# A change to a kernel

A Trainium2 kernel in raw Bass. Each change is traced through the code before it is run; then its result is given, and at the end why.

## The inputs

From the reference program:

~~~python
D_MODEL = 2048
BATCH = 1
SEQ = 256
DEPTH = 1
GRID_W = 64
CTX_LEN = 256
N_MIXERS = 3
N_MOD = 6
EPS = 1e-6
NEG_INF = -1e30
D_FF = 5632
FFN_CONV = 3
CHUNK = 128
A_WIDTH = 2 * D_MODEL
A_GROUPS = 16
NA_HEADS = 16
NA_HEAD_DIM = D_MODEL // NA_HEADS
NA_KH_MAX = 8
NA_KW = 16
RNN_WIDTH = D_MODEL
RNN_HEADS = 16
RNN_HEAD_DIM = RNN_WIDTH // RNN_HEADS
RNN_CONV = 4
RG_C = 8.0
N_A_LAYERS = (DEPTH + N_MIXERS - 1) // N_MIXERS
N_B_LAYERS = (DEPTH + N_MIXERS - 2) // N_MIXERS
N_C_LAYERS = (DEPTH + N_MIXERS - 3) // N_MIXERS
DEPTH_2 = 2
CHUNK_2 = 64
N_META = 16
ROPE_THETA = 500000.0
NORM_EPS = 1e-5
N_A_LAYERS_2 = DEPTH_2 // 2
N_B_LAYERS_2 = DEPTH_2 - N_A_LAYERS_2
A_HEADS = 8
A_HEAD_DIM = D_MODEL // (2 * A_HEADS)
A_ROT = A_HEAD_DIM // 4
A_QBLOCK = 128
B_HEAD_DIM = 64
B_Q_HEADS = D_MODEL // B_HEAD_DIM
B_KV_HEADS = 4
B_GROUP = B_Q_HEADS // B_KV_HEADS
B_ROT = B_HEAD_DIM // 4
WINDOW = 128
WINDOW_CHUNKS = WINDOW // CHUNK_2
_drawn_inputs = setup_inputs
def setup_inputs(seed=0):
    out = dict(first_inputs(seed))
    for name, value in second_inputs(seed + 1).items():
        if name != "x":
            out[name + "_2"] = value
    return out
def setup_inputs(seed=0):
    import zlib
    import numpy as np
    out = dict(_drawn_inputs(seed))
    spreads = {}
    factors = {'ffn_conv_b': 3.44,
     'a_norm_2': 3.418,
     'a_lambda_q2_2': 3.05,
     'a_subln_2': 6.989,
     'kv_norm_2': 8.0,
     'b_norm_2': 8.0,
     'b_sinks_2': 8.0,
     'final_norm_2': 2.751}
    for name, (base, spread) in spreads.items():
        noise = np.random.default_rng([zlib.crc32(name.encode()), seed]).standard_normal(out[name].shape)
        drawn = base * np.exp(spread * noise) if base else spread * noise
        out[name] = jnp.asarray(drawn.astype(out[name].dtype))
    for name, factor in factors.items():
        out[name] = (out[name] * factor).astype(out[name].dtype)
    return out
~~~

## The kernel

This version passes the check below. Parts that the changes do not touch are left out, as marked.

~~~python
from contextlib import ExitStack
import concourse.bass as bass
from concourse import mybir
F32 = mybir.dt.float32
F32R = mybir.dt.float32r
ALU = mybir.AluOpType
ACT = mybir.ActivationFunctionType
AX = mybir.AxisListType
P = 128
D = 2048
T = 256
NM = 16
L = T + NM
KT = D // P
EPS1, EPS2 = 1e-6, 1e-5
# ... lines 16 to 26 left out
G_IN = 8
G_OUT = G_IN + 16
G_FFN = []
# ... lines 30 to 49 left out
def due(t, step, items=True, before=True):
# ... lines 51 to 57 left out
KB = 1024
BASE = 16512
O_RAW, O_HI, O_LO = BASE, BASE + 32 * KB, BASE + 48 * KB
O_XT = BASE + 64 * KB
O_V = BASE + 98 * KB
O_W = BASE + 130 * KB
O_ACC = BASE + 164 * KB
O_H = BASE + 180 * KB
O_ADA = BASE + 196 * KB
# ... lines 67 to 73 stand in the diff
def tiles_at(t, first):
    return range(6) if t == first else range(2 * t - 4, 2 * t - 2) if 4 < t < 10 else ()
class Own:
    def __init__(self, eng, sem, base=0):
        self.eng, self.sem, self.base, self.n = eng, sem, base, 0
    def __call__(self, ins):
        self.n += 1
        ins.then_inc(self.sem, 1)
        self.eng.wait_ge(self.sem, self.base + self.n)
def units_before(G):
    return 8 * G - 64
def program(nc, a, out):
    with ExitStack() as ctx:
        sems = {}
        def sem(name):
            if name not in sems:
                sems[name] = ctx.enter_context(nc.semaphore(name))
            return sems[name]
        def place(name, shape, off, dt=F32):
            return nc.alloc_sbuf_tensor_at(name, shape, dt, offset=off)
# ... lines 94 to 97 left out
        xth = place("xth", [P, KT, T], O_XT, F32R)
        xtl = place("xtl", [P, KT, T], O_XT + 17408, F32R)
        xmh = place("xmh", [P, KT, L], O_XT, F32R)
# ... lines 101 to 105 left out
        us = place("us", [P, 2, 512], O_H + 4 * KB)
        utmp = place("utmp", [P, 512], O_H + 8 * KB)
        gvb = place("gvb", [P, 512], O_H + 10 * KB)
        wsr = place("wsr", [P, 2, 128], O_H + 12 * KB)
        wsc = place("wsc", [P, 2, 2, 128], O_H + 13 * KB)
        acc = place("acc", [P, 2, D], O_ACC)
        ada = place("ada", [P, 2, 1024], O_ADA)
# ... lines 113 to 119 stand in the diff
        sg = place("sg", [P, 4, T], O_W + 4 * KB)
        yv = place("yv", [P, 4, T], O_W + 8 * KB)
        hs = place("hs", [P, 4, T], O_W + 12 * KB)
        ntmp = place("ntmp", [P, 2, L], O_V + 16 * KB)
        dg = place("dg", [P, 3, P], O_V + 21 * KB)
        junk = place("junk", [P, D], O_V + 24 * KB)
        bcast = place("bcast", [P, D], O_W + 24 * KB)
# ... lines 127 to 149 left out
        bxh = place("bxh", [P, KT, T], O_W, F32R)
# ... lines 151 to 172 left out
        gb2 = place("gb2", [P, 2, 512], O_V + 28 * KB)
        ident = place("ident", [P, P], O_S)
        ones = place("ones", [P, P], O_S + 512)
        cols = place("cols", [P, 114], O_S + 1024)
        mcol = place("mcol", [P, 4, KT], O_S + 1536)
        acol = place("acol", [P, KT], O_S + 1792)
        ccol = place("ccol", [P, KT], O_S + 1856)
# ... lines 180 to 186 stand in the diff
        C_C, C_G0, C_G1, C_AN, C_KVN, C_BN = (slice(16 * i, 16 * i + 16) for i in range(6))
        C_BS, C_SUB = 96, 112
        ld = [sem(f"slab{i}_loaded") for i in range(4)]
        ada_used = sem("ada01_used")
        hi_ready, lo_ready, unit_used = sem("hi_ready"), sem("lo_ready"), sem("unit_used")
        al = [sem(f"ada{i}_loaded") for i in range(2)]
        ada_step = sem("ada_step")
# ... lines 194 to 202 left out
        def _(sp):
            def slab(G, q, w, k, col):
                if isinstance(G, int) and G == G_IN:
                    sp.wait_ge(ada_used, 4 * (G - 1) + q + 1)
                else:
                    sp.wait_ge(lo_ready, units_before(G) - 8 + 2 * q + 2)
                dst = raw[:, q].rearrange("p u k n -> p (u k) n")
                sp.dma_start(dst, tiles(w)[k][:, :, bass.ds(col, 512)]).then_inc(ld[q], 16)
# ... lines 211 to 214 left out
            for j in range(2):
                for i0, loop in (((0, False), (1, True)) if j == 0 else ((0, True),)):
                    def four(i):
                        for q in range(4):
                            if loop:
                                sp.wait_ge(ada_used, 16 * j + 4 * i + q - 3)
                            src = ada_w[bass.ds(i * 512 + q * 128, 128), j * D:(j + 1) * D]
                            sp.dma_start(rawv[:, q], src).then_inc(ld[q], 16)
# ... lines 223 to 265 left out
        def _(pool):
            pool.memset(ident[:, :], 0.0).then_inc(sem("pool_own"), 1)
            pool.memset(ones[:, :], 1.0).then_inc(sem("const_ready"), 1)
            pool.memset(neghalf[:, :], -0.5).then_inc(sem("pool_own"), 1)
# ... lines 270 to 273 left out
            def acc_start(j, slot, n):
                pool.memset(acc[:, slot], 0.0).then_inc(sem("acc_zeroed"), 1)
                pool.wait_ge(sem("acc_zeroed"), n + 1)
                if n:
                    pool.wait_ge(sem("acc_started"), 16 * n)
                pool.dma_start(acc[0:1, slot], ada_b[:, j * D:(j + 1) * D]).then_inc(sem("acc_started"), 16)
            def stream_ada(j, k0, start=0, end=KT):
                for first, loop in (((0, False), (1, True)) if k0 == 0 else ((start, True),)):
                    def two(k):
                        for half in range(2):
                            if loop:
                                pool.wait_ge(ada_step, 2 * k + 2 * k0 - 1 + half)
                            src = ada_w[bass.ds(k * P, P), j * D + half * 1024:j * D + half * 1024 + 1024]
                            pool.dma_start(ada[:, half], src).then_inc(al[half], 16)
                    if loop:
                        with pool.Fori(first, end) as k:
                            two(k)
                    else:
                        two(first)
# ... lines 293 to 299 stand in the diff
            pool.wait_ge(sem("mred"), 1)
            acc_start(2, 0, 0)
            stream_ada(2, 0)
            pool.wait_ge(sem("mred"), 2)
# ... lines 304 to 306 left out
            rsqrt("v", 8, 12, 2, 1.0 / GW, EPS1)
            stream_ada(3, 16, 2)
            pool.wait_ge(sem("mred"), 3)
# ... lines 310 to 316 stand in the diff
            rsqrt("f", 24, 28, 2, 1.0 / D, EPS1)
            pool.wait_ge(sem("ss_a"), 1)
            pool.wait_ge(sem("meta_squared"), 1)
            pool.wait_ge(sem("rs"), RS_AT["f"])
            own = Own(pool, sem("pool_own"), 2)
            rf = st[:, 28:30]
            own(pool.tensor_tensor(st[:, 44:46], rf, rf, ALU.mult))
# ... lines 324 to 326 left out
            pool.tensor_tensor(st[:, 40:42], st[:, 36:38], rf, ALU.mult).then_inc(sem("rs"), 1)
            for i in range(ITEMS):
                pool.wait_ge(sem("oss"), i + 1)
                x, y = st[:, 100:101], st[:, 101:102]
                pool.tensor_scalar(x, x, 1.0 / 256, EPS2, ALU.mult, ALU.add).then_inc(sem("ors1"), 1)
                pool.wait_ge(sem("ors1"), i + 1)
                pool.tensor_tensor(y, x, neghalf[:, 0:1], ALU.pow).then_inc(sem("ors"), 1)
# ... lines 334 to 343 left out
        def _(act):
            def load(dst, src, name):
                act.dma_start(dst, src).then_inc(sem(name), 16)
            def cast(G, r, first=False):
                if r % 2 == 0:
                    act.wait_ge(ld[r // 2], G * 16 + 16)
                if not first:
                    act.wait_ge(unit_used, units_before(G) + (r - 3))
                act.activation(whi[:, r % 4], raw[:, r // 2, r % 2], ACT.Copy).then_inc(hi_ready, 1)
# ... lines 353 to 359 left out
            def part(name, n, srcs, i, col=64):
                nb = len(srcs)
                for b, src in enumerate(srcs):
                    w = src.shape[0]
                    if isinstance(i, int) and PART_AT[name] + i * nb + b == 0:
                        pass
                    else:
                        act.wait_ge(sem("part"), i * nb + (PART_AT[name] + b))
                    act.activation(ps[0:w, 7:8, :], src[:, bass.ds(n * 512, 512)].rearrange("p (o n) -> p o n", o=1),
                                   ACT.Square, accum_out=st[0:w, bass.ds(n * nb + (col + b), 1)])\
# ... lines 370 to 379 stand in the diff
            vecs = (a["c"][0], a["norm_g"][0, 0], a["norm_g"][0, 1], a["a_norm_2"][0], a["kv_norm_2"], a["b_norm_2"][0])
            for i, src in enumerate(vecs):
                load(rows[16 * i:16 * i + 16, 0, :], src.rearrange("(r q) -> r q", q=P), "rows_loaded")
            load(rows[0:16, 1, :], a["a_b_s"][0], "rows_loaded")
            load(rows[16:18, 1, :], a["a_subln_2"][0].rearrange("(r q) -> r q", q=P), "rows_loaded")
# ... lines 385 to 387 left out
            def v_out(c, par):
                act.wait_ge(unit_used, c * 8 + 8)
# ... lines 390 to 392 left out
                    act.wait_ge(sem("v_ready"), c * 2 + (tok + 1))
                    act.activation(utmp[:, None, :], v[:, bass.ds(c, 1), tok, :], ACT.Square,
                                   accum_out=st[:, bass.ds(c * 2 + (64 + tok), 1)]).then_inc(sem("ssv"), 1)
# ... lines 396 to 402 stand in the diff
            def ws_load(c):
                load(wsr[:, :, :], a["a_w_s"][0].rearrange("g p q -> p g q")[:, bass.ds(c * 2, 2), :], "ws_loaded")
            def gv_load(c):
                load(gvb[:, :], a["a_g_v"][0:1, bass.ds(c * 512, 512)].broadcast_to([P, 512]), "gv_loaded")
# ... lines 407 to 413 left out
            def u_out(c, par):
                act.wait_ge(unit_used, c * 8 + 72)
# ... lines 416 to 424 left out
            def u_chunk(c, par, first=False, last=False):
                for r in range(8):
# ... lines 427 to 438 left out
                    if r == 6:
                        act.wait_ge(sem("ws_turned"), c + 1)
                        act.wait_ge(sem("rs"), RS_AT["v"])
                        for tok in range(2):
                            act.activation(wsc[:, tok].rearrange("p g q -> p (g q)"), ps[:, 6, 0:256], ACT.Copy,
                                           scale=st[:, 12 + tok:13 + tok]).then_inc(sem("wsc_ready"), 1)
# ... lines 445 to 456 left out
            for t in range(16):
                if t == 3:
                    u_out(7, 1)
                if t == 7:
                    us_out(7)
# ... lines 462 to 467 stand in the diff
                    if t == 5:
                        act.wait_ge(sem("resid"), n * 2)
                        part("n2", n - 1, [h[:, 0], h[:, 1]], n - 1)
                    cast(*at(G_OUT + n * 2, t))
            out_chunk(1)
            with act.Fori(2, 4) as n:
                out_chunk(n)
            for t in range(4):
# ... lines 476 to 485 stand in the diff
                                   scale=cw[:, 1, bass.ds(blk + n, 1)]).then_inc(sem(fsem), 1)
            def value_out(F):
                act.wait_ge(unit_used, units_of(F) + 16)
                taps(yv, 4, F * 4 + 44, "yv_ready")
            def h_out(F, f):
                act.wait_ge(sem("hs_done"), F + 1)
                act.activation(hth[:, bass.ds(f * 4, 4), :], hs[:, :, :], ACT.Copy).then_inc(sem("hth_ready"), 1)
            for p, ((f0, nf), (gu, gd)) in enumerate(zip(FPARTS, G_FFN)):
                ubase = units_before(gu) - 16 * f0
                units_of = lambda F, ub=ubase: F * 16 + ub
                def pair(f, first=False):
                    F = f + f0
                    for t in range(16):
# ... lines 499 to 502 left out
                        if t == 11:
                            act.wait_ge(unit_used, units_of(F) + 8)
                            act.wait_ge(sem("hs_done"), F)
                            taps(yg, 0, F * 4, "yg_ready")
                        if t == 13:
# ... lines 508 to 514 stand in the diff
                with act.Fori(1, nf) as f:
                    pair(f)
                for t in range(8 * nf):
                    if p == 2 and t == 0:
                        load(bcast[:, :], a["final_g"].rearrange("(o n) -> o n", o=1).broadcast_to([P, D]), "bcast_loaded")
                        act.wait_ge(sem("mred"), 4)
                        load(hm[0:NM, :], a["meta_tokens_2"], "meta_loaded")
                    if p == 2 and t == 9:
                        act.wait_ge(sem("meta_loaded"), 16)
                        act.wait_ge(sem("yv_done"), NF)
                        act.activation(ps[0:NM, 4:8, :], hm[0:NM, :].rearrange("p (b n) -> p b n", n=512), ACT.Square,
                                       accum_out=st[0:NM, 34:35]).then_inc(sem("meta_squared"), 1)
# ... lines 527 to 557 left out
            def banks_out(n, G, func, dst, done):
                for c in range(4):
                    if c < 3:
                        act.wait_ge(bank_done, n * 3 + (c + 1))
                    else:
                        act.wait_ge(unit_used, units_before(G))
# ... lines 564 to 583 left out
            def group_act(j, t, before=True):
                if t == 1:
# ... lines 586 to 588 left out
                    act.activation(qt[:, :, :], qs[:, :, :], ACT.Copy).then_inc(sem("qk_moved"), 1)
                    act.activation(kt_[:, :, :], ks[:, :, :], ACT.Copy).then_inc(sem("qk_moved"), 1)
# ... lines 591 to 598 left out
            def heads(j, items=True, before=True):
                for t in range(24):
                    if items:
                        group_act(j, t, before)
                    if t == 11:
                        banks_out(3 * j, G_A + (3 * j + 1), ACT.Copy, qs, "bank_read")
                    if t == 19:
# ... lines 606 to 612 stand in the diff
            heads(1, True, False)
            with act.Fori(2, 4) as j:
                heads(j)
            def gate_out(g):
                banks_out(12 + g, G_GATE + g + 1, ACT.Tanh, gth, "gth_ready")
            def oth_out(g):
                act.wait_ge(sem("g_prod"), g + 1)
                act.activation(oth[:, 4 * g:4 * g + 4, :], g2[:, :, :], ACT.Copy).then_inc(sem("oth_ready"), 1)
# ... lines 621 to 633 left out
            with act.Fori(1, 4) as j:
                for r in range(8):
                    if r == 3:
                        y_out(j - 1)
                    if r == 7:
                        act.wait_ge(sem("y_added"), j * 3)
                        part("b", j - 1, [h[:, 0], hm[0:NM], h[:, 1]], j - 1)
# ... lines 641 to 643 left out
                cast(G_KV, r)
            act.wait_ge(sem("y_added"), 12)
            part("b", 3, [h[:, 0], hm[0:NM], h[:, 1]], 3)
# ... lines 647 to 653 stand in the diff
                    nk = (144, L)[n // 2 % 2]
                    act.wait_ge(sem("b_max"), n + 1)
                    act.activation(st[:, 136:140], st[:, 132:136], ACT.Exp).then_inc(sem("b_sexp"), 1)
                    for i in range(4):
                        act.activation(eb_[:, i, 0:nk], sb_[:, i, 0:nk], ACT.Exp, bias=st[:, 128 + i:129 + i],
# ... lines 659 to 666 left out
            def pair_out(n, func, dst, done):
                for tok in range(2):
                    if tok == 0:
                        act.wait_ge(sem("pair_done"), n + 1)
                    else:
                        act.wait_ge(unit_used, units_before(G_B + n + 1))
# ... lines 673 to 679 stand in the diff
                    load(tabq[:, :, :, :], a["tab_q"], "tabq_loaded")
                    load(sinkb[:, :], a["b_sinks_2"].broadcast_to([P, 32]), "tabq_loaded")
                if t == 4:
                    act.wait_ge(sem("vb_turned"), 1)
                    for b, (c0, w) in enumerate(BLK):
                        bank, col = ((6, 0), (6, 256), (7, 0))[b]
                        cp = act.activation(vb[0:w, b, :], ps[0:w, bank, col:col + 256], ACT.Copy)
# ... lines 687 to 720 left out
        def _(dve):
            def lo(G, r):
                dve.wait_ge(hi_ready, units_before(G) + (r + 1))
                dve.tensor_tensor(wlo[:, r % 4], raw[:, r // 2, r % 2], whi[:, r % 4].bitcast(F32),
                                  ALU.subtract).then_inc(lo_ready, 1)
            def ada_add(k, kt, half, slot):
                dve.wait_ge(al[half], k * 16 + 16)
                if not isinstance(k, int) or k:
                    dve.wait_ge(ada_step, k * 2 + (half - 1))
                y = acc[:, slot, half * 1024:half * 1024 + 1024]
                dve.scalar_tensor_tensor(out=y, in0=ada[:, half], scalar=ccol[:, bass.ds(kt, 1)], in1=y,
                                         op0=ALU.mult, op1=ALU.add).then_inc(ada_step, 1)
            def total(name, outs, col=64, end=None):
                nb = outs.shape[1]
                dve.wait_ge(sem("part"), PART_AT[name] + 4 * nb if end is None else end)
                dve.tensor_reduce(outs, st[:, col:col + 4 * nb].rearrange("p (n b) -> p b n", b=nb), AX.X,
                                  ALU.add).then_inc(sem("ss_" + ("a" if col == 80 else name)), 1)
            def diagonals(name, cols_widths):
                dve.wait_ge(sem("rs"), RS_AT[name])
                for i, (c, w) in enumerate(cols_widths):
                    d = dve.tensor_scalar(dg[0:w, i, 0:w], ident[0:w, 0:w], st[0:w, c:c + 1], None, ALU.mult)
                d.then_inc(sem("dg"), 1)
            def spread(name, t, dests, first=4):
                m = len(dests)
                def low(i):
                    n, xh, xl = dests[i % m][0:3]
                    k = i // m
                    dve.wait_ge(sem("nh"), TILES0[name] + i + 1)
                    dve.tensor_tensor(xl[:, k, 0:n], ntmp[:, i % 2, 0:n], xh[:, k, 0:n].bitcast(F32),
                                      ALU.subtract).then_inc(sem("nl"), 1)
                for k in tiles_at(t, first):
                    for e, (n, xh, xl, gain, shift) in enumerate(dests):
                        i = k * m + e
                        dve.wait_ge(sem("nt"), TILES0[name] + k + 1)
                        if i > 1:
                            dve.wait_ge(sem("nl"), TILES0[name] + i - 1)
                        src, dst = ps[:, 4 + k % 4, 0:n], ntmp[:, i % 2, 0:n]
                        if e:
                            src = ps[:, 4 + k % 4, 0:2 * (P + NM)].rearrange("p (b q) -> p b q", q=P + NM)[:, :, 0:P]
                            dst = dst.rearrange("p (b q) -> p b q", q=P)
                        if shift is None:
                            ins = dve.tensor_scalar(dst, src, gain[:, k:k + 1], None, ALU.mult)
                        else:
                            ins = dve.tensor_scalar(dst, src, gain[:, k:k + 1], shift[:, k:k + 1], ALU.mult, ALU.add)
                        ins.then_inc(sem("ntmp"), 1)
                        if i:
                            low(i - 1)
                if KT - 1 in tiles_at(t, first):
                    low(KT * m - 1)
            own = Own(dve, sem("dve_own"))
            dve.wait_ge(sem("ccol_ready"), 1)
            for j in range(2):
                def four(i, j):
                    for q in range(4):
                        dve.wait_ge(ld[q], i * 16 + (64 * j + 16))
                        if not isinstance(i, int) or i + j + q:
                            dve.wait_ge(ada_used, i * 4 + (16 * j + q))
                        if isinstance(i, int) and q == 0:
                            dve.tensor_scalar(acc[:, j], rawv[:, q], ccol[:, 0:1], None, ALU.mult).then_inc(ada_used, 1)
                        else:
                            dve.scalar_tensor_tensor(out=acc[:, j], in0=rawv[:, q], scalar=ccol[:, bass.ds(i * 4 + q, 1)],
                                                     in1=acc[:, j], op0=ALU.mult, op1=ALU.add).then_inc(ada_used, 1)
# ... lines 783 to 788 left out
                if j == 0:
                    dve.wait_ge(sem("cols_turned"), 1)
                    dve.tensor_copy(cols[:, :], ps[:, 0, 0:114]).then_inc(sem("cols_ready"), 1)
                    diagonals("n1", ((4, P), (5, P)))
            dve.wait_ge(sem("cols_ready"), 1)
            dve.wait_ge(sem("mred"), 2)
            own(dve.tensor_copy(mcol[:, 0:2], ps[:, 1, 0:32].rearrange("p (m k) -> p m k", k=KT)))
            dve.scalar_tensor_tensor(out=acol[:, :], in0=mcol[:, 1], scalar=1.0, in1=cols[:, C_G0],
                                     op0=ALU.add, op1=ALU.mult).then_inc(sem("gain_n1"), 1)
            dve.wait_ge(sem("gain_n1"), 1)
            n1_dests = [(T, xth, xtl, acol, mcol[:, 0])]
            def v_chunk(c):
                for r in range(8):
                    if isinstance(c, int):
                        spread("n1", c * 8 + r, n1_dests, 0)
                    if isinstance(c, int) and c + r == 0:
                        dve.wait_ge(sem("acc_started"), 16)
# ... lines 806 to 812 left out
            def u_mix(c):
                for tok in range(2):
# ... lines 815 to 820 left out
                    for g in range(2):
                        ins = dve.scalar_tensor_tensor(
# ... lines 823 to 825 left out
                    ins.then_inc(sem("us_done"), 1)
            def us_lo(c):
                dve.wait_ge(sem("ush_ready"), c * 2 + 2)
                for tok in range(2):
                    dve.tensor_tensor(usl[:, bass.ds(c * 4, 4), tok * P:tok * P + P],
                                      ps[:, 6 + tok, :].rearrange("p (k q) -> p k q", q=P),
                                      ush[:, bass.ds(c * 4, 4), tok * P:tok * P + P].bitcast(F32),
                                      ALU.subtract).then_inc(sem("usl_ready"), 1)
            dve.wait_ge(sem("acc_started"), 32)
            def u_chunk(c, first=False):
                for r in range(8):
                    if first and r == 4:
                        dve.wait_ge(sem("ssv"), 16)
                        dve.tensor_reduce(st[:, 8:10], st[:, 64:80].rearrange("p (c t) -> p t c", t=2), AX.X,
                                          ALU.add).then_inc(sem("ssv_ready"), 1)
# ... lines 841 to 851 left out
            def residual(n, par, gate, s, base):
                gy = gy1 if s == "resid" else gy2
                for tok in range(2):
# ... lines 855 to 861 left out
                    dve.tensor_tensor(hc, hc, y, ALU.add).then_inc(sem(s), 1)
            for n in range(4):
                for t in range(16):
                    if n == 0 and t == 5:
                        u_mix(7)
                    if n == 0 and t == 7:
# ... lines 868 to 874 stand in the diff
                        if n == 1:
# ... lines 876 to 904 stand in the diff
                    dve.scalar_tensor_tensor(out=y[:, n, 1:T], in0=ps[:, bank + n, 0:T - 1],
                                             scalar=cw[:, 0, bass.ds(blk + n, 1)], in1=y[:, n, 1:T],
                                             op0=ALU.mult, op1=ALU.add).then_inc(sem("tap_" + ysem), 1)
                for n in range(4):
                    dve.wait_ge(sem("tap_" + ysem), F * 4 + (n + 1))
                    ins = dve.scalar_tensor_tensor(out=y[:, n, 0:T - 1], in0=ps[:, bank + n, 1:T],
                                                   scalar=cw[:, 2, bass.ds(blk + n, 1)], in1=y[:, n, 0:T - 1],
                                                   op0=ALU.mult, op1=ALU.add)
                ins.then_inc(sem(done), 1)
# ... lines 914 to 918 left out
            def h_lo(F, f):
                dve.wait_ge(sem("hth_ready"), F + 1)
                dve.tensor_tensor(htl[:, bass.ds(f * 4, 4), :], hs[:, :, :], hth[:, bass.ds(f * 4, 4), :].bitcast(F32),
                                  ALU.subtract).then_inc(sem("htl_ready"), 1)
            def gained(n):
                dve.wait_ge(sem("part"), PART_AT["f"] + 4 * n + 2)
# ... lines 925 to 927 left out
            for p, ((f0, nf), (gu, gd)) in enumerate(zip(FPARTS, G_FFN)):
                def pair(f, first=False):
                    F = f + f0
                    for t in range(16):
                        if first and p and t == 3:
                            dve.wait_ge(unit_used, units_before(gu))
# ... lines 934 to 938 left out
                        if t == 11:
                            side_taps(yg, 0, F * 4, "yg_ready", F, "yg_done")
                        if first and p == 0:
# ... lines 942 to 949 stand in the diff
                for t in range(8 * nf):
                    n, r = t // (2 * nf), t % (2 * nf)
                    if t == 3:
# ... lines 953 to 955 left out
                    if n and r == 3:
                        dve.wait_ge(unit_used, units_before(gd) + 2 * nf * n)
# ... lines 958 to 965 left out
            dve.wait_ge(unit_used, units_before(G_A))
# ... lines 967 to 982 left out
            dve.tensor_scalar(st[:, 112:114], cols[:, C_SUB:C_SUB + 2], 0.4, None, ALU.mult).then_inc(sem("lam_sum"), 1)
# ... lines 984 to 987 left out
            dve.tensor_scalar(st[0:1, 119:120], st[0:1, 118:119], -0.2, None, ALU.add).then_inc(sem("nlam"), 1)
            def rope(j, q):
# ... lines 990 to 999 left out
                dve.tensor_tensor(x, x, rt2[:, :, :], ALU.add).then_inc(sem("rope_done"), 1)
            def item_dve(t, j, items=True, before=True):
# ... lines 1002 to 1015 left out
                for i, back in due(t, 4, items, before):
# ... lines 1017 to 1024 left out
                    dve.scalar_tensor_tensor(out=wd[:, 0:nk], in0=ex[:, 1, 0:nk], scalar=st[:, 110:111],
                                             in1=wd[:, 0:nk], op0=ALU.mult, op1=ALU.add).then_inc(sem("a_w"), 1)
# ... lines 1027 to 1058 left out
            def gate(g):
                for c in range(4):
                    dve.wait_ge(sem("gth_ready"), g * 4 + c + 1)
                    dve.scalar_tensor_tensor(out=g2[:, c, :], in0=gth[:, c, :], scalar=1.0, in1=ps[:, c, 0:L],
                                             op0=ALU.add, op1=ALU.mult).then_inc(sem("bank_read"), 1)
# ... lines 1064 to 1066 left out
            def otl_out(g):
                dve.wait_ge(sem("oth_ready"), g + 1)
                dve.tensor_tensor(otl[:, 4 * g:4 * g + 4, :], g2[:, :, :], oth[:, 4 * g:4 * g + 4, :].bitcast(F32),
                                  ALU.subtract).then_inc(sem("g_done"), 1)
# ... lines 1071 to 1112 left out
            def rope_k():
# ... lines 1114 to 1118 left out
                dve.tensor_tensor(kk[:, 0:2, :], kt1[:, :, :], kt2[:, :, :], ALU.add).then_inc(sem("kk_ready"), 1)
                dve.wait_ge(sem("tabq_loaded"), 32)
            qv = qx[:, :, :].rearrange("p t (h d) -> p t h d", d=BH)
            def quad_dve(t):
                for n in quads(t, 4):
# ... lines 1124 to 1135 left out
                    dve.tensor_tensor(st[:, 132:136], sink, st[:, 124:128], ALU.subtract).then_inc(sem("b_max"), 1)
# ... lines 1137 to 1160 left out
            def gb(j):
                for tok in range(2):
                    dve.wait_ge(sem("gb_ready"), j * 2 + tok + 1)
                    dve.scalar_tensor_tensor(out=gb2[:, tok, :], in0=gb1[:, tok, :], scalar=1.0, in1=ps[:, tok, :],
                                             op0=ALU.add, op1=ALU.mult).then_inc(sem("pair_read"), 1)
# ... lines 1166 to 1168 left out
            def ob_lo(j):
                dve.wait_ge(sem("obh_ready"), j + 1)
                for tok in range(2):
                    ins = dve.scalar_tensor_tensor(
# ... lines 1173 to 1175 left out
                ins.then_inc(sem("obl_ready"), 1)
# ... lines 1177 to 1196 left out
            for j in range(1, 4):
                for r in range(8):
                    if r == 3:
                        dve.wait_ge(unit_used, units_before(G_BOUT + j))
                        residual(j - 1, (j - 1) % 2, None, "resid_b", 0)
                    lo(G_BOUT + j, r)
            dve.wait_ge(unit_used, units_before(G_BOUT + 4))
            residual(3, 1, None, "resid_b", 0)
            total("z", st[:, 56:58])
            dve.wait_ge(sem("rs"), RS_AT["z"])
# ... lines 1207 to 1211 left out
        def _(pe):
            def tok_unit(G, r, xh, xl, k0, bank, first, last, chunk=None):
                pe.wait_ge(lo_ready, units_before(G) + (r + 1))
# ... lines 1215 to 1224 left out
                mm.then_inc(unit_used, 1)
            def chan_unit(G, r, xh, xl, n_tok, bank, first, last, chunk=None, counted=False, resid=None):
                pe.wait_ge(lo_ready, units_before(G) + (r + 1))
# ... lines 1228 to 1239 left out
                mm.then_inc(unit_used, 1)
            def turned_tile(name, k):
                if k == 0:
                    pe.wait_ge(sem("dg"), DG_AT[name])
# ... lines 1244 to 1249 stand in the diff
                for d, (src, c0, w) in enumerate(srcs):
                    mm = pe.matmul(ps[:, 4 + k % 4, c0:c0 + w], src[0:w, k * P:k * P + P], dg[0:w, d, 0:w],
                                   start=True, stop=True)
                mm.then_inc(sem("nt"), 1)
            def normed(name, r):
                if r < 6:
                    turned_tile(name, 2 * r + 4)
                    turned_tile(name, 2 * r + 5)
                pe.wait_ge(sem("nl"), TILES0[name] + (1 + (name == "b")) * (2 * r + 2))
            def column(slot, bank, c0):
# ... lines 1260 to 1265 stand in the diff
                    pe.matmul(ps[:, 4 + n, :], ones[:, :], acc[:, slot, n * 512:n * 512 + 512],
                              start=True, stop=True).then_inc(sem(done), 1)
            pe.wait_ge(sem("const_ready"), 3)
            pe.wait_ge(sem("c_loaded"), 16)
            pe.transpose(ps[:, 2, 0:16], crows[:, :], ident[0:16, 0:16]).then_inc(sem("c_turned"), 1)
            pe.wait_ge(sem("rows_loaded"), 16 * 8)
            pe.transpose(ps[:, 0, 0:96], rows[0:96, 0, :], ident[0:96, 0:96])
            pe.transpose(ps[:, 0, 96:114], rows[0:18, 1, :], ident[0:18, 0:18]).then_inc(sem("cols_turned"), 1)
# ... lines 1274 to 1276 left out
                turned_tile("n1", k)
# ... lines 1278 to 1306 left out
            def u_chunk(c, par, first=False):
                if first:
                    pe.wait_ge(sem("v_ready"), 14)
                    pe.wait_ge(ada_step, 32)
# ... lines 1311 to 1313 left out
                for r in range(8):
                    if r == 1:
# ... lines 1316 to 1318 left out
                        else:
                            pe.wait_ge(sem("usl_ready"), c * 2 - 2)
# ... lines 1321 to 1335 left out
            for n in range(4):
# ... lines 1337 to 1342 left out
                for t in range(16):
                    if n == 0 and t == 4:
                        pe.wait_ge(sem("wsc_ready"), 16)
# ... lines 1346 to 1371 stand in the diff
                    for r in range(8):
                        if first and p == 0:
                            normed("n2", r)
                        chan_unit(gu + f * 2, r, xth, xtl, T, 0, r == 0, r == 7,
# ... lines 1376 to 1388 left out
                for t in range(8 * nf):
# ... lines 1390 to 1394 left out
                    if p == 0 and t == 6:
                        pe.wait_ge(sem("yv_done"), nf)
                        pe.wait_ge(ada_step, 128)
# ... lines 1398 to 1632 left out
~~~

## The check

Each version is built for the chip and then run in the instruction-level simulator with its race detector on. The run must end, and the outputs must be finite and agree with the reference within bounds. A version can fail by a data race, a semaphore race, a deadlock, NaN or inf, wrong values, a read of memory that it has not written, or a refusal by the build. The simulator fills memory that was never written with NaN and refuses most reads of bytes that still belong to an earlier tile.

## Change 1, to the kernel above

~~~diff
--- before.py
+++ after.py
@@ -67,7 +67,10 @@
 O_S = BASE + 204 * KB
 def at(G, t):
     return G + t // 8, t % 8
+ADA4_AT = [(0, 13), (0, 15)] + [(n, t) for n in (1, 2) for t in range(16) if t % 4 < 3] + [(3, t) for t in range(6)]
+ADA5_AT = (0, 2, 4, 5, 6, 8, 10, 12, 13, 14)
 TILES0 = {"n1": 0, "n2": 16, "a": 32, "b": 48}
+RS1_AT = {"n1": 1, "v": 2, "f": 3, "b": 4, "z": 5}
 RS_AT = {"n1": 1, "v": 2, "n2": 3, "f": 4, "a": 5, "b": 6, "z": 7}
 PART_AT = {"n2": 0, "f": 8, "b": 24, "z": 36}
 DG_AT = {"n1": 1, "n2": 2, "a": 3, "b": 4}
@@ -113,7 +116,7 @@
         h = place("h", [P, 2, D], O_H)
         hth = place("hth", [P, 16, T], O_V, F32R)
         htl = place("htl", [P, 16, T], O_V + 16 * KB, F32R)
-        cw = place("cw", [P, 4, 88], O_W + 16 * KB)
+        cw = place("cw", [P, 4, 88], O_W + 32 * KB)
         gy1 = place("gy1", [P, 2, 512], O_XT)
         gy2 = place("gy2", [P, 2, 512], O_W + 18 * KB)
         yg = place("yg", [P, 4, T], O_W)
@@ -180,7 +183,7 @@
         st = place("st", [P, 160], O_S + 1920)
         neghalf = place("neghalf", [P, 8], O_S + 2560)
         rows = place("rows", [96, 6, P], O_V)
-        crow = place("crow", [88, 4, P], O_V)
+        crow = place("crow", [88, 4, P], O_XT + 8 * KB)
         crows = place("crows", [16, P], O_V + 3 * KB)
         brow = place("brow", [1, 2, D], O_W)
         ps = ctx.enter_context(nc.psum_tensor("ps", [P, 8, 512], F32))
@@ -293,7 +296,7 @@
             def rsqrt(name, cin, cout, w, scale, eps, parts=P):
                 x, y = st[0:parts, cin:cin + w], st[0:parts, cout:cout + w]
                 pool.tensor_scalar(x, x, scale, eps, ALU.mult, ALU.add).then_inc(sem("rs1"), 1)
-                pool.wait_ge(sem("rs1"), RS_AT[name] - (RS_AT[name] > RS_AT["a"]))
+                pool.wait_ge(sem("rs1"), RS1_AT[name])
                 pool.tensor_tensor(y, x, neghalf[0:parts, 0:w], ALU.pow).then_inc(sem("rs"), 1)
             pool.wait_ge(sem("ss_n1"), 2)
             rsqrt("n1", 0, 4, 2, 1.0 / D, EPS1)
@@ -310,7 +313,8 @@
             acc_start(4, 1, 2)
             stream_ada(4, 32)
             pool.wait_ge(sem("ss_n2"), 1)
-            rsqrt("n2", 16, 20, 2, 1.0 / D, EPS1)
+            pool.tensor_tensor(st[:, 20:22], st[:, 16:18], neghalf[:, 0:2], ALU.pow).then_inc(sem("rs"), 1)
+            pool.wait_ge(sem("dg"), DG_AT["n2"])
             acc_start(5, 0, 3)
             stream_ada(5, 48)
             pool.wait_ge(sem("ss_f"), 1)
@@ -370,10 +374,17 @@
                        .then_inc(sem("part"), 1)
             def spread(name, t, dests, first=4):
                 for k in tiles_at(t, first):
-                    for e, (n, xh) in enumerate(dests):
-                        i = k * len(dests) + e
-                        act.wait_ge(sem("ntmp"), TILES0[name] + i + 1)
-                        act.activation(xh[:, k, 0:n], ntmp[:, i % 2, 0:n], ACT.Copy).then_inc(sem("nh"), 1)
+                    act.wait_ge(sem("nt"), TILES0[name] + k + 1)
+                    for e, (n, xh, gain, shift) in enumerate(dests):
+                        src, dst = ps[:, 4 + k % 4, 0:n], xh[:, k, 0:n]
+                        if e:
+                            src = ps[:, 4 + k % 4, 0:2 * (P + NM)].rearrange("p (b q) -> p b q", q=P + NM)[:, :, 0:P]
+                            dst = dst.rearrange("p (b q) -> p b q", q=P)
+                        if shift is None:
+                            hi = act.activation(dst, src, ACT.Copy, scale=gain[:, k:k + 1])
+                        else:
+                            hi = act.activation(dst, src, ACT.Identity, bias=shift[:, k:k + 1], scale=gain[:, k:k + 1])
+                        hi.then_inc(sem("nh"), 1)
             act.wait_ge(sem("c_turned"), 1)
             act.activation(ccol[:, :], ps[:, 2, 0:KT], ACT.Silu).then_inc(sem("ccol_ready"), 1)
             load(brow[:, :, :], ada_b[:, 0:2 * D].rearrange("o (j n) -> o j n", n=D), "bias_loaded")
@@ -396,7 +407,9 @@
             def v_chunk(c, par, first=False):
                 for r in range(8):
                     if isinstance(c, int):
-                        spread("n1", c * 8 + r, [(T, xth)], 0)
+                        if c + r == 0:
+                            act.wait_ge(sem("gain_n1"), 1)
+                        spread("n1", c * 8 + r, [(T, xth, acol, mcol[:, 0])], 0)
                     if r == 3 and not first:
                         v_out(c - 1, 1 - par)
                     cast(G_IN + c, r, first and r < 4)
@@ -462,6 +475,10 @@
                     act.wait_ge(sem("ws_loaded"), 16 * 8)
                     act.wait_ge(sem("gv_loaded"), 16 * 8)
                     load(h[:, :, :], a["x"][0].rearrange("(b p) n -> p b n", p=P), "x_loaded")
+                if t == 9:
+                    for i in range(3):
+                        load(crow[:, i, :], a["ffn_conv_w"][0, i].rearrange("(r q) -> r q", q=P), "crow_loaded")
+                    load(crow[:, 3, :], a["ffn_conv_b"][0].rearrange("(r q) -> r q", q=P), "crow_loaded")
                 cast(*at(G_OUT, t))
             def out_chunk(n):
                 for t in range(16):
@@ -476,10 +493,7 @@
                 cast(G_FFN[0][0], t)
             act.wait_ge(sem("resid"), 8)
             part("n2", 3, [h[:, 0], h[:, 1]], 3)
-            act.wait_ge(unit_used, units_before(G_OUT + 8))
-            for i in range(3):
-                load(crow[:, i, :], a["ffn_conv_w"][0, i].rearrange("(r q) -> r q", q=P), "crow_loaded")
-            load(crow[:, 3, :], a["ffn_conv_b"][0].rearrange("(r q) -> r q", q=P), "crow_loaded")
+            act.wait_ge(sem("mcol3"), 1)
             def taps(y, bank, blk, fsem):
                 for n in range(4):
                     act.activation(y[:, n], ps[:, bank + n, 0:T], ACT.Identity, bias=cw[:, 3, bass.ds(blk + n, 1)],
@@ -508,7 +522,9 @@
                             act.wait_ge(sem("yg_done"), F + 1)
                             act.activation(sg[:, :, :], yg[:, :, :], ACT.Silu).then_inc(sem("sg_ready"), 1)
                         if first and p == 0:
-                            spread("n2", t, [(T, xth)])
+                            if t == 4:
+                                act.wait_ge(sem("gain_n2"), 1)
+                            spread("n2", t, [(T, xth, acol, mcol[:, 2])])
                         if not (first and p == 0 and t < 4):
                             cast(*at(gu + f * 2, t))
                 pair(0, True)
@@ -606,7 +622,7 @@
                         banks_out(3 * j + 1, G_A + (3 * j + 2), ACT.Copy, ks, "bank_read")
                     item_act(t, j, items, before)
                     if not items:
-                        spread("a", t, [(L, xmh)])
+                        spread("a", t, [(L, xmh, cols[:, C_AN], None)])
                     if items or t > 3:
                         cast(*at(G_A + j * 3, t))
             heads(0, False, False)
@@ -647,7 +663,7 @@
             load(tabB[:, :, :], a["tab_b"], "tabB_loaded")
             load(rotB[:, :], a["rot_b"], "tabB_loaded")
             for r in range(4, 8):
-                spread("b", r, [(L, xmh), (T, bxh)])
+                spread("b", r, [(L, xmh, cols[:, C_KVN], None), (T, bxh, cols[:, C_BN], None)])
                 cast(G_KV, r)
             def quad_act(t):
                 for n in quads(t, 4):
@@ -673,7 +689,7 @@
                     act.activation(dst[:, tok, :], ps[:, tok, :], func, scale=0.5 if func == ACT.Tanh else 1.0)\
                        .then_inc(sem(done), 1)
             for t in range(72):
-                spread("b", t + 8, [(L, xmh), (T, bxh)])
+                spread("b", t + 8, [(L, xmh, cols[:, C_KVN], None), (T, bxh, cols[:, C_BN], None)])
                 if t == 3:
                     act.wait_ge(unit_used, units_before(G_KV + 1))
                     act.activation(kk[:, :, :], ps[:, 0:4, 0:L], ACT.Copy).then_inc(sem("kk_raw"), 1)
@@ -868,7 +884,18 @@
                         us_lo(7)
                     if n == 0 and t == 12:
                         dve.wait_ge(sem("mred"), 3)
-                        dve.tensor_copy(mcol[:, 2], ps[:, 4, 0:KT]).then_inc(sem("mcol3"), 1)
+                        dve.tensor_reduce(mcol[:, 2], ps[:, 4:8, :].rearrange("p b (k q) -> p (b k) q", q=P), AX.X,
+                                          ALU.add).then_inc(sem("mcol3"), 1)
+                    if n == 2 and t == 8:
+                        dve.wait_ge(sem("conv_turned"), 1)
+                        dve.tensor_copy(cw[:, :, :].rearrange("p i b -> p (i b)"), ps[:, 5, 0:352])\
+                           .then_inc(sem("cw_ready"), 1)
+                    if n == 3 and t == 15:
+                        dve.wait_ge(sem("mred"), 4)
+                        own(dve.tensor_reduce(mcol[:, 3], ps[:, 4:8, :].rearrange("p b (k q) -> p (b k) q", q=P), AX.X,
+                                              ALU.add))
+                        dve.scalar_tensor_tensor(out=acol[:, :], in0=mcol[:, 3], scalar=1.0, in1=cols[:, C_G1],
+                                                 op0=ALU.add, op1=ALU.mult).then_inc(sem("gain_n2"), 1)
                     if n and t == 3:
                         dve.wait_ge(unit_used, units_before(G_OUT) + 16 * n)
                         dve.wait_ge(sem("x_loaded"), 32)
@@ -876,29 +903,23 @@
                             dve.wait_ge(sem("m2b_ready"), 4)
                         residual(n - 1, (n - 1) % 2, acc[:, 0], "resid", 0)
                     lo(*at(G_OUT, 16 * n + t))
-                    step = t - t // 4
-                    if n == 1 and t == 0:
+                    if n == 0 and t == 13:
                         dve.wait_ge(sem("acc_started"), 48)
-                    if n in (1, 2) and t % 4 != 3:
-                        ada_add(32 + 6 * (n - 1) + step // 2, 6 * (n - 1) + step // 2, step % 2, 1)
-                    if n == 3 and t < 8:
-                        ada_add(32 + 12 + t // 2, 12 + t // 2, t % 2, 1)
+                    if (n, t) in ADA4_AT:
+                        i = ADA4_AT.index((n, t))
+                        ada_add(32 + i // 2, i // 2, i % 2, 1)
             dve.wait_ge(unit_used, units_before(G_OUT + 8))
             residual(3, 1, acc[:, 0], "resid", 0)
-            for t in range(4):
-                if t == 2:
-                    total("n2", st[:, 16:18])
+            for t in range(2):
                 lo(G_FFN[0][0], t)
-            dve.wait_ge(sem("conv_turned"), 1)
-            dve.tensor_copy(cw[:, :, :].rearrange("p i b -> p (i b)"), ps[:, 0, 0:352]).then_inc(sem("cw_ready"), 1)
+            dve.wait_ge(sem("part"), PART_AT["n2"] + 8)
+            own(dve.tensor_reduce(st[:, 16:18], st[:, 64:72].rearrange("p (n b) -> p b n", b=2), AX.X, ALU.add))
+            dve.tensor_scalar(st[:, 16:18], st[:, 16:18], 1.0 / D, EPS1, ALU.mult, ALU.add).then_inc(sem("ss_n2"), 1)
+            lo(G_FFN[0][0], 2)
             diagonals("n2", ((20, P), (21, P)))
-            dve.wait_ge(sem("mred"), 4)
-            own(dve.tensor_copy(mcol[:, 3], ps[:, 1, 0:KT]))
-            dve.scalar_tensor_tensor(out=acol[:, :], in0=mcol[:, 3], scalar=1.0, in1=cols[:, C_G1],
-                                     op0=ALU.add, op1=ALU.mult).then_inc(sem("gain_n2"), 1)
+            lo(G_FFN[0][0], 3)
             dve.wait_ge(sem("gain_n2"), 1)
             dve.wait_ge(sem("mcol3"), 1)
-            dve.wait_ge(sem("acc_started"), 64)
             def side_taps(y, bank, blk, ysem, F, done):
                 dve.wait_ge(sem(ysem), F * 4 + 4)
                 for n in range(4):
@@ -942,8 +963,13 @@
                             spread("n2", t, [(T, xth, xtl, acol, mcol[:, 2])])
                         if not (first and p == 0 and t < 4):
                             lo(*at(gu + f * 2, t))
-                        if p == 0 and t % 2 == 0:
-                            ada_add(f * 4 + (48 + t // 4), f * 4 + t // 4, t // 2 % 2, 0)
+                        if p == 0 and first and t == 12:
+                            dve.wait_ge(sem("acc_started"), 64)
+                        if p == 0 and first and t in (12, 14):
+                            ada_add(48, 0, (t - 12) // 2, 0)
+                        if p == 0 and not first and t in ADA5_AT:
+                            i = ADA5_AT.index(t)
+                            ada_add(f * 5 + (44 + i // 2), f * 5 + (i // 2 - 4), i % 2, 0)
                 pair(0, True)
                 with dve.Fori(1, nf) as f:
                     pair(f)
@@ -1244,6 +1270,7 @@
                 steps = 1 + (name == "b")
                 if k >= 4:
                     pe.wait_ge(sem("ntmp"), TILES0[name] + steps * (k - 3))
+                    pe.wait_ge(sem("nh"), TILES0[name] + steps * (k - 3))
                 srcs = ((h[:, 0], 0, P), (h[:, 1], P, P))
                 if name in "ab":
                     srcs = ((h[:, 0], 0, P), (hm[:, :], P, NM), (h[:, 1], P + NM, P))
@@ -1260,6 +1287,10 @@
                 for b in range(KT):
                     mm = pe.matmul(ps[:, bank, c0 + b:c0 + b + 1], acc[:, slot, b * P:b * P + P], ones[:, 0:1],
                                    start=True, stop=True)
+                mm.then_inc(sem("mred"), 1)
+            def turned_sums(slot):
+                for b in range(KT):
+                    mm = pe.transpose(ps[:, 4 + b // 4, b % 4 * P:b % 4 * P + P], acc[:, slot, b * P:b * P + P], ident[:, :])
                 mm.then_inc(sem("mred"), 1)
             def row_all(slot, done):
                 for n in range(4):
@@ -1346,26 +1377,29 @@
                         us_turn(7)
                     if n == 0 and t == 8:
                         pe.wait_ge(ada_step, 64)
-                        column(1, 4, 0)
+                        pe.wait_ge(sem("usl_ready"), 16)
+                        turned_sums(1)
+                    if n == 2 and t == 0:
+                        pe.wait_ge(sem("crow_loaded"), 64)
+                        pe.wait_ge(sem("mcol3"), 1)
+                        for i in range(4):
+                            mm = pe.transpose(ps[:, 5, 88 * i:88 * i + 88], crow[:, i, :], ident[0:88, 0:88])
+                        mm.then_inc(sem("conv_turned"), 1)
+                    if n == 3 and t == 10:
+                        pe.wait_ge(ada_step, 96)
+                        pe.wait_ge(sem("cw_ready"), 1)
+                        turned_sums(1)
                     if n == 0 and t % 2 == 0:
                         pe.wait_ge(sem("usl_ready"), t + 2)
                     tok_unit(*at(G_OUT, 16 * n + t), ush, usl, 2 * t, 2 * (n % 2), t == 0, t == 15)
-            pe.wait_ge(sem("crow_loaded"), 64)
-            for i in range(4):
-                mm = pe.transpose(ps[:, 0, 88 * i:88 * i + 88], crow[:, i, :], ident[0:88, 0:88])
-            mm.then_inc(sem("conv_turned"), 1)
-            pe.wait_ge(ada_step, 96)
-            column(1, 1, 0)
+            pe.wait_ge(sem("gain_n2"), 1)
             for k in range(4):
                 turned_tile("n2", k)
-            pe.wait_ge(sem("cw_ready"), 1)
             for p, ((f0, nf), (gu, gd)) in enumerate(zip(FPARTS, G_FFN)):
                 def pair(f, first=False):
                     F = f + f0
                     if first:
-                        if p == 0:
-                            pe.wait_ge(sem("gain_n2"), 1)
-                        else:
+                        if p:
                             pe.wait_ge(sem("resid_f"), 8 * p - 2)
                     else:
                         pe.wait_ge(sem("yg_done"), F)
~~~

### Trace

1. Hunks in order.
 - Tables ADA4_AT, ADA5_AT and RS1_AT.
 - `cw` to O_W+32K; `crow` to O_XT+8K.
 - Pool: `rs1` counts; the n2 rsqrt becomes one pow; a `dg` wait before acc_start(5).
 - ACT `spread`: reads PSUM banks 4-7 directly, waits `nt`; new `gain_n1`, `gain_n2`, `mcol3` waits; crow loads at out t==9.
 - DVE: `mcol[:,2]`, `mcol[:,3]` as reductions over banks 4-7; cw copy from bank 5; ada_add reschedule; n2 statistics.
 - PE: `nh` wait in turned_tile; `turned_sums`; conv transposes at n==2; waits moved.

2. Placement. `cw` takes 4*88*4 = 1408 B at O_W+32K; O_ACC is O_W+34K, so 640 B remain. `bcast` ends at O_W+32K; yg, sg, yv, hs and gy2 are lower. The placements of ush/usl are left out. `crow` takes 2048 B at O_XT+8K; gy1 covers 0-4K, and xth is its other printed owner before FFN. Is xth still being read when the loads issue? At t==9 ACT has passed cast(G_OUT+1, 0), which waits unit_used >= 136-3 = 133, and the u units end at 128. Closed. The n2 spread rewrites xth only after PE has passed `conv_turned`'s transposes in its order.

3. `rs1` now rises for n1, v, f, b, z: 1, 2, 3, 4, 5. The old formula skipped "a" as well. `rs` still gets its third increment from the pow. DVE: own(reduce), then tensor_scalar increments ss_n2; pool waits 1. `part` needs 0+8, the same eight as before. Pool then waits dg >= 2; DVE's diagonals need only rs 3, issued before that wait. No cycle.

4. turned_sums. transpose puts acc[:, slot, 128b..] in bank 4+b//4, column 128*(b%4). The reduction over q gives 16 column sums on the 128 partitions, matching the former column matmul. It has one PSUM input and an SBUF output on DVE; legal.

5. Banks 4-7 at n=0, t=8. us_turn(7) used banks 6 and 7. PE waits usl_ready 16, given by us_lo(7), which itself waits ush_ready 16, so both readers are finished. DVE reaches us_lo(7) at t==7 before lo 7, so PE is not starved. DVE at t==12 waits mred 3. PE's own units use banks 0,1 or 2,3.

6. Does ACT's `part` scratch, `ps[0:w, 7:8, :]`, hit these sums? part 0 waits resid 2, from DVE n=1,t=3, after the t=12 reduction. part 2 runs in out_chunk(3) at t==5; PE's second turned_sums at t==10 follows unit 9, whose lo followed cast 9, issued on ACT's strict FIFO queue after that part. part 3 waits resid 8, and DVE completed the reduction through own() earlier. All three are ordered.

7. Conv transposes at n=2,t=0 write bank 5, 352 columns, after crow_loaded 64 (4*16) and mcol3. DVE copies at t==8 behind conv_turned; turned_sums at n=3 waits cw_ready. ACT's taps come after its gain_n2 wait, incremented after the cw copy on DVE. Closed.

8. ADA4 count: 2 + 12 + 12 + 6 = 32, i//2 from 0 to 15. First: k=32 waits al 33*16. Last at (3,5), giving ada_step 96, which PE needs at t==10. Acc slot 1: pool memsets after mred 3, then DMA brings acc_started to 48; DVE waits 48 at (0,13). PE issued mred 3 at its t=8, needing only lo up to 7. DVE's mred 4 wait at (3,15) needs lo up to 9. Neither loops.

9. ADA5: two steps in pair 0 (k=48), ten per later pair. f=1 gives k=49..53, kt=1..5; f=3 gives 59..63, kt=11..15. The old schedule of 4 per pair over 16 implies nf=4, so 1+15 = 16. acc_started 64 is waited at t==12 first. ada_step reaches 128 for the PE wait. Slot 0's last residual read precedes ss_n2 and so the memset.

10. gain_n2. acol is rewritten at n=3,t=15: do n1 readers remain? ACT's n1 reads finish before `nh`, waited by DVE's low() for all 16 tiles. mcol[:,3] is completed by own() before acol reads it. ACT waits gain_n1 / gain_n2 before its reads, and mcol3 for the shift. `cols` was written before gain_n1.

11. Spread itself. hi = Identity(scale*x+shift) rounded to F32R; DVE forms ntmp separately and subtracts hi. If the two differ by an fp32 rounding, lo absorbs it, so values hold. The e==1 slice takes 0:128 and 144:272 of 288 columns; dst is [P,2,128]. Scale and bias are [P,1] operands of ACT; wsc already used Copy with such a scale.

12. Reuse of the banks: tile k waits `ntmp` and now `nh` at TILES0+steps*(k-3), with steps 2 for b, covering both readers. After the last tile normed's nl wait reaches 16 (32 for b), which implies nh. Could the nh wait block? For r=1, k=7 needs nh 4; ACT issues tiles 0-5 in its first batch, tiles 4 and 5 being turned at normed(0) from nh 1 and 2. It moves on.

13. PE before n2 tiles: gain_n2 comes after DVE's reads of the sums in banks 4-7, dg 2 comes after residual(3) on banks 2,3, so the FFN units may write 0-3. The removed ACT wait on units_before(G_OUT+8) protected crow in O_V, now elsewhere; DVE keeps that wait before ntmp and dg.

14. Remaining question: ACT and DVE both wait only `nt` and read one bank together. Nothing orders the two reads. The Trainium skill, on PSUM bank collisions, says that ScalarE and VectorE reads on the same bank and quadrant at once raise an error on silicon. The bytes are unchanged by either, so it is no read/write conflict; whether the simulator's detector reports read against read is not settled by any printed line. This stays open.

15. ACT's xh writes formerly followed DVE's ntmp. Now they follow nt, behind dg from DVE: that covers gy1 under xth. For b, DVE work between its diagonals and spread is left out.

16. Weighing: counts, values and write ordering close. The riskiest access is ACT reading a tile's bank beside DVE; the `nh` wait protects it against PE's rewrite, not against DVE's concurrent read. Forecast: it should pass, and if it fails, a bank conflict in the n1 spread comes first.

Verdict before the run: it passes the check (chance of passing: 73 in 100).

### Result

The version failed with a data race.

~~~text
PsumBankConflict: PSUM bank conflict (core 0): DVE READ(ps) and the earlier Activation READ(ps) both use PSUM bank 4, partitions 0-31, and nothing orders them: the earlier instruction is Activation instruction #13 and engine DVE is only synchronized with Activation instructions through #12.
Prior Instruction I-1468 : ACT Activation wait:S[nt]>=1 out=[dt.float32r@xth_53_set:[[4096, 128], [1, 256]]] in=[dt.float32@ps_set+2048:[[4096, 128], [1, 256]], dt.float32@mcol_132_set:[[64, 128], [1, 1]], dt.float32@acol_133_set:[[16, 128], [1, 1]], 0] func=ActivationFunctionType.Identity  update:S[nh]++1
Current Instruction I-5046 : DVE TensorScalarPtr wait:S[nt]>=1 out=[dt.float32@ntmp_78_set:[[544, 128], [1, 256]]] in=[dt.float32@ps_set+2048:[[4096, 128], [1, 256]], dt.float32@acol_133_set:[[16, 128], [1, 1]], dt.float32@mcol_132_set:[[64, 128], [1, 1]]] op0=AluOpType.mult reverse0=False op1=AluOpType.add reverse1=False apply_transpose=False is_tensor_scalar_addr=False is_scalar_tensor_tensor=False is_tensor_tensor_scan=False negate_second_output=False  update:S[ntmp]++1
~~~

## Trying a fix

Step 14 found this. The new ACT `spread`, Activation #13, reads bank 4 on `nt`>=1, as DVE I-5046 does. DVE must wait until `nh` counts all `m` ACT reads of tile `k`; ACT waiting on `ntmp` instead would restore the removed dependence.

~~~diff
--- before.py
+++ after.py
@@ -769,4 +769,5 @@
                         i = k * m + e
                         dve.wait_ge(sem("nt"), TILES0[name] + k + 1)
+                        dve.wait_ge(sem("nh"), TILES0[name] + m * (k + 1))
                         if i > 1:
                             dve.wait_ge(sem("nl"), TILES0[name] + i - 1)
~~~

The count is 1 for tile 0 of n1 and 50 for tile 0 of b, where both ACT reads precede the first DVE read. PE's `ntmp` and `nh` waits already separate tiles that share a bank. ACT's spread waits for no DVE result of its own tile, and its preceding cast needs only earlier `nl` counts, so no cycle appears. The remaining risk is a later bank conflict or race hidden behind this one, perhaps in left-out lines. Chance of passing: 82 in 100.

The patched version failed with a data race.

~~~text
RaceCondition: Single-core race (core 0)
READ(ntmp_78) without proper synchronization with prior op WRITE(ntmp_78) which is DVE instruction #40, but this READ is only synchronized with DVE instructions through #39.
Prior Instruction I-5047 : DVE TensorScalarPtr wait:S[nh]>=1 out=[dt.float32@ntmp_78_set:[[544, 128], [1, 256]]] in=[dt.float32@ps_set+2048:[[4096, 128], [1, 256]], dt.float32@acol_133_set:[[16, 128], [1, 1]], dt.float32@mcol_132_set:[[64, 128], [1, 1]]] op0=AluOpType.mult reverse0=False op1=AluOpType.add reverse1=False apply_transpose=False is_tensor_scalar_addr=False is_scalar_tensor_tensor=False is_tensor_tensor_scan=False negate_second_output=False  update:S[ntmp]++1
[cut]
~~~

### A second try, on top of the first

The first fault is gone: the I-5047 wait now shows `nh`>=1, and the race it hid shows, which the first patch missed. I-5047 writes `ntmp` slot 0 for n1 item 0 as DVE #40, and a later read knows DVE only through #39. The message is cut before the reader; from the code it is `low(0)`, called after item 1's write. `low` waits `nh` for item i. Formerly ACT waited `ntmp` i+1 before incrementing `nh`, so that count also proved the DVE write complete. The change's ACT `spread` waits `nt` and reads PSUM, so `nh` covers only `xh`. Queue order does not complete a write before the same engine reads it. `low` needs its own wait for `ntmp` i+1, beside `nh`. Placed there it covers every item in all four names and the final `low(KT * m - 1)`.

~~~diff
--- before.py
+++ after.py
@@ -763,4 +763,5 @@
                     k = i // m
                     dve.wait_ge(sem("nh"), TILES0[name] + i + 1)
+                    dve.wait_ge(sem("ntmp"), TILES0[name] + i + 1)
                     dve.tensor_tensor(xl[:, k, 0:n], ntmp[:, i % 2, 0:n], xh[:, k, 0:n].bitcast(F32),
                                       ALU.subtract).then_inc(sem("nl"), 1)
~~~

The write of item i increments `ntmp` to TILES0+i+1 and precedes `low(i)` in DVE's order, so the wait always ends. The next write's uncounted increment follows the counted ones on the same engine, as with `tap_` counts. Slot reuse remains guarded by `nl` i-1, and no ACT reader of `ntmp` is left. The risk is another ordering that ACT's dropped `ntmp` wait supplied, above all for aliased SBUF in the left-out a and b parts. Chance of passing: 77 in 100.

The patched version passed the check.

The second run confirms that both orderings pass together: ACT's reads of a tile, then DVE's, and each `ntmp` write before `low` reads it. The `nh` wait was run alone, and that run failed by the second fault. The `ntmp` wait was run only on top of the `nh` wait. The patched version was not run on a chip. The patch cures both faults and keeps ACT's direct PSUM read. It gives up the overlap of the two readers on one tile.

## Why change 1 failed

The rule that decides the first fault is that two engines may not access one bank and quadrant together, reads against reads included. The Trainium skill's PSUM page states it: a chip that overlaps the reads gets `PSUM_COLLISION`, status 1004, and mostly wrong data (not run), so the checker is not objecting alone.

The second fault has its own rule: with no explicit drain between, an engine's read of bytes that it has just written needs a wait that covers the write, because queue order starts instructions in order without making the data visible. The Trainium skill's VectorE page says this of consecutive DVE instructions. Its measurements also found that one intervening DVE instruction removes the stale read. One always stands between the `ntmp` write and its `low` here, so for this fault the runs show the checker's objection and not that a chip would read stale data.

Before the change one ACT wait, on `ntmp`, protected both places. It put ACT's work after DVE's PSUM read, and ACT itself read only SBUF there. It also carried the completed `ntmp` write back to DVE through `nh`. The new `nh` wait in `turned_tile` replaces neither order, since it only holds back PE's later write.

The trace in hindsight. Step 14 reached the first fault: ACT and DVE "both wait only `nt` and read one bank together. Nothing orders the two reads." It then set this aside because "the bytes are unchanged by either", and left open whether the simulator reports read against read. Unchanged bytes are the wrong test, since colliding readers can get wrong data, and the result files the `PsumBankConflict` under data race.

The printed code was enough. The removed ACT line `act.wait_ge(sem("ntmp"), TILES0[name] + i + 1)` was the edge from DVE's read to ACT's work, and nothing in DVE's unchanged `spread` waits for ACT's read of the same tile before its own: the `nh` waits that it has passed by then, in `low`, are for earlier items, and at tile 0 there is none.

The same removed line held the second fault, which no step raised. Step 11 says that "DVE forms ntmp separately and subtracts hi" and, for this subtraction, checks only the rounding. It does not ask what now tells `low` that the `ntmp` write is complete. Step 15 followed the dropped wait for ACT's `xh` writes alone. Step 16's "counts, values and write ordering close" is therefore false for the `ntmp` write.

Step 12's "covering both readers" holds only against PE's rewrite, as step 16 notes. Step 16 even named "a bank conflict in the n1 spread" as the first possible failure, yet forecast a pass. An unordered pair on one bank, already established, should have decided the forecast.

To carry over. When a change makes a second engine read a PSUM tile directly instead of an SBUF copy, check that a semaphore orders the two readers of each bank and quadrant, since two reads collide as well. A wait that only holds back the next matmul into the bank does not do that. When the change also removes the second engine's wait for the copy, list every order that passed through that wait, including the first engine's own read of what it wrote.
